# A change to a kernel

A Trainium2 kernel in raw Bass. Each change is traced through the code before it is run; then its result is given, and at the end why.

## The inputs

From the reference program:

~~~python
D_MODEL = 1024
BATCH = 1
SEQ = 256
DEPTH = 2
N_HEADS = 16
HEAD_DIM = D_MODEL // N_HEADS
CONV_WIDTH = 31
D_FF = ((8 * D_MODEL // 3) + 127) // 128 * 128
N_EXPERTS = 8
TOP_K = 2
Q_BLOCK = 128
EPS = 1e-6
N_A_LAYERS = (DEPTH + 1) // 2
N_B_LAYERS = DEPTH - N_A_LAYERS
N_DENSE = (DEPTH + 1) // 2
N_MOE = DEPTH // 2
FORGET_BIAS_MEAN = 2.0
DEPTH_2 = 1
HEAD_DIM_2 = 64
MIX_WIDTH = D_MODEL
ATT_HEADS = 8
GDN_HEADS = 8
ATT_WIDTH = ATT_HEADS * HEAD_DIM_2
GDN_WIDTH = GDN_HEADS * HEAD_DIM_2
MOBA_BLOCK = 256
MOBA_TOPK = 3
MOBA_QCHUNK = 32
GDN_CHUNK = 64
CONV_WIDTH_2 = 4
D_FF_2 = 4 * D_MODEL
REL_BUCKETS = 32
REL_MAX_EXACT = 16
REL_MAX_DIST = 128
IN_SIZES = [ATT_WIDTH, ATT_WIDTH, ATT_WIDTH, 3 * GDN_WIDTH, GDN_WIDTH, GDN_HEADS, GDN_HEADS]
IN_COLS = sum(IN_SIZES)
_drawn_inputs = setup_inputs
def setup_inputs(seed=0):
    out = dict(first_inputs(seed))
    for name, value in second_inputs(seed + 1).items():
        if name != "x":
            out[name + "_2"] = value
    return out
def setup_inputs(seed=0):
    import zlib
    import numpy as np
    out = dict(_drawn_inputs(seed))
    spreads = {}
    factors = {}
    for name, (base, spread) in spreads.items():
        noise = np.random.default_rng([zlib.crc32(name.encode()), seed]).standard_normal(out[name].shape)
        drawn = base * np.exp(spread * noise) if base else spread * noise
        out[name] = __import__('jax').numpy.asarray(drawn.astype(out[name].dtype))
    for name, factor in factors.items():
        out[name] = (out[name] * factor).astype(out[name].dtype)
    return out
~~~

## The kernel

This version passes the check below. Parts that the changes do not touch are left out, as marked.

~~~python
from contextlib import ExitStack
import numpy as np
import concourse.bass as bass
from concourse import mybir
F32 = mybir.dt.float32
I32 = mybir.dt.int32
F32R = mybir.dt.float32r
ALU = mybir.AluOpType
ACT = mybir.ActivationFunctionType
AX = mybir.AxisListType.X
P = 128
D = 1024
SEQ = 256
TT = SEQ // P
DC = D // P
EPS = 1e-6
NEG = -1e30
HEADS = 16
# ... lines 19 to 22 left out
EXPERTS = 8
# ... lines 24 to 33 left out
BY, FROM = 4, 32
ROUNDS = -(-TAPS // BY)
SLOTS = 6
UNIT = 4096
N_WIN, N_WOUT, N_FFN, N_Q, N_KV, N_O = 4, 2, 17, 2, 4, 2
NATIVE = N_WIN + 1
# ... lines 40 to 51 left out
CONST = {n: i * P for i, n in enumerate(CONST_NAMES)}
# ... lines 53 to 60 left out
N_CONST = TOKENS + TT
VEC = {}
N_VEC = 0
for _name, _n in [("mix0", DC), ("ffn0", DC), ("mix1", DC), ("kv", DC), ("b_in", 2 * DC),
# ... lines 65 to 108 left out
class Banks:
    def __init__(self, full, free):
        self.full, self.free, self.uses, self.at, self.next = full, free, [0] * 8, {}, 0
    def add(self, name):
        b = self.next
        self.at[name] = (b, self.uses[b])
        self.uses[b] += 1
        self.next = (b + 1) % 8
    def add_at(self, name, b):
        self.at[name] = (b, self.uses[b])
        self.uses[b] += 1
class Pair:
    def __init__(self, hi, lo, lo_order="cs"):
        self.hi = hi.rearrange("p (c t s) -> p c t s", t=TT, s=P)
        if lo_order == "cs":
            self.lo = lo.rearrange("p (c t s) -> p c t s", t=TT, s=P)
        else:
            self.lo = lo.rearrange("p (t c s) -> p c t s", t=TT, s=P)
def build(nc, dr, out, dbg=None):
    with ExitStack() as ctx:
        def sb(name, cols, dt=F32):
            return ctx.enter_context(nc.sbuf_tensor(name, [P, cols], dt))
        sems = {}
        def S(name):
            if name not in sems:
                sems[name] = ctx.enter_context(nc.semaphore(name))
            return sems[name]
        def sb2(name, cols):
            with nc.sbuf_tensor(name, [P, cols], F32) as plain:
                pass
            return plain, sb(name + "_r", cols, F32R)
        with nc.sbuf_tensor("ring", [P, SLOTS * UNIT], F32) as ring:
            pass
        raw = sb("raw", RAW * UNIT)
# ... lines 143 to 150 stand in the diff
        f3, f3_r = sb2("f3", 2048)
        g1 = sb("g1", 2048)
        gb = sb("gb", 2 * D)
        cst = sb("cst", N_CONST)
        vec = sb("vec", N_VEC)
        nar = sb("nar", N_NARROW)
        row = sb("row", N_ROW)
        ss = sb("ss", 16)
        mid, mid_r = sb2("mid", 512)
# ... lines 160 to 162 left out
        ps = [ctx.enter_context(nc.psum_tensor(f"ps{b}", [P, 512], F32)) for b in range(8)]
        X = x_t[:, :].rearrange("p (t d) -> p t d", t=TT)
        H = h_t[:, :].rearrange("p (t d) -> p t d", t=TT)
        HT = ht_t[:, :].rearrange("p (c s) -> p c s", c=DC)
        OTS = [ht_t[:, :].rearrange("p (t d) -> p t d", t=TT), f3[:, 0:1024].rearrange("p (t d) -> p t d", t=TT)]
# ... lines 168 to 173 left out
        pre = Banks([S(f"full{b}") for b in range(8)], [S(f"free{b}") for b in range(8)])
        post = Banks(pre.full, pre.free)
        def plan_norm(B, u):
            for j in range(4):
                B.add(("T", u, j))
        def plan_attention(B, a, heads):
            turn = {"n": B.next}
            def in_turn(name):
                B.add_at(name, turn["n"] % 6)
                turn["n"] += 1
            for h in range(heads + 3):
# ... lines 185 to 188 left out
                if h >= 3 and (h - 3) % 4 == 0:
                    B.add_at(("O", a, (h - 3) // 4), 6 + (h - 3) // 4 % 2)
# ... lines 191 to 203 left out
            pre.add(("gate", i))
            pre.add(("a", i))
        for i in CONV_PE:
            pre.add(("cv", i))
        pre.add(("hk",))
        pre.add(("mu",))
# ... lines 210 to 230 stand in the diff
            pre.add_at(("wo", tt, c), b)
        pre.next = (pre.next + 4) % 8
        plan_norm(pre, 3)
        spare = [b for b in range(4) if b not in [pre.at[("T", 3, j)][0] for j in range(4)]] + [0, 1, 2]
        pre.add_at(("rows_lg",), spare[0])
        pre.add_at(("logits",), spare[1])
        pre.add_at(("pos",), spare[2])
        post.uses = list(pre.uses)
# ... lines 239 to 241 left out
        post.add_at(("rows_ab",), post.at[("g", 1)][0])
        for tt in range(TT):
# ... lines 244 to 250 left out
        for tt in range(TT):
            post.add(("v2", tt))
        post.add(("gT",))
        for tt, j in ((0, 0), (0, 1), (0, 2), (1, 0)):
            post.add(("tm", tt, j))
        post.add_at(("tm", 1, 1), post.at[("gcum",)][0])
        post.add_at(("tm", 1, 2), post.at[("gT",)][0])
        post.next = post.at[("tm", 0, 0)][0]
        plan_attention(post, 1, GH)
        for n, tt in (("QT", 0), ("QDT", 0), ("KK", 0), ("QT", 1), ("QDT", 1),
                      ("KK", 1), ("QK", 0), ("C0", 0), ("QK", 1), ("C0", 1)):
# ... lines 262 to 269 left out
        for tt in range(TT):
            for q in range(2):
                post.add(("UW", tt, q))
        for name in (("B", 0), ("B", 1), ("T", 1), ("B", 2), ("T", 2), ("QA", 3), ("QA", 1), ("QA", 2)):
# ... lines 274 to 281 left out
        for tt in range(TT):
            post.add(("og", tt))
        plan_norm(post, 7)
        for i in range(FT2 // 2):
            post.add_at(("up", i), (i + post.at[("T", 7, 3)][0] + 1) % 4)
        for tt in range(TT):
            for c in range(2):
                post.add_at(("mlp", tt, c), 4 + 2 * tt + c)
        def opened(pe, B, name):
            b, k = B.at[name]
            if k:
                pe.wait_ge(B.free[b], k)
            return ps[b]
        def closed(B, name, ins):
            ins.then_inc(B.full[B.at[name][0]], 1)
        def filled(eng, B, name):
            b, k = B.at[name]
            eng.wait_ge(B.full[b], k + 1)
            return ps[b]
        def let_go(B, name, ins):
            b, k = B.at[name]
            ins.then_inc(B.free[b], 1)
            return B.free[b], k + 1
        class Chain:
            def __init__(self, eng, name):
                self.eng, self.sem, self.n = eng, S(name), 0
            def __call__(self, ins):
                self.n += 1
                ins.then_inc(self.sem, 1)
                self.eng.wait_ge(self.sem, self.n)
            def go(self, ins):
                self.n += 1
                ins.then_inc(self.sem, 1)
            def join(self, back=0):
                if self.n - back > 0:
                    self.eng.wait_ge(self.sem, self.n - back)
        ATH = big_r[:, 0:1024].rearrange("p (b f s) -> p b f s", b=2, f=2)
        ATL = big_r[:, 1024:2048].rearrange("p (b f s) -> p b f s", b=2, f=2)
        PRF = big[:, 2048:3072].rearrange("p (b n) -> p b n", b=2)
        SGF = big[:, 3072:4096].rearrange("p (b n) -> p b n", b=2)
        ROWS = {1: f2[:, 0:SEQ], 2: big[:, 3072:3072 + SEQ]}
        ROWS_Q = big[:, 3072 + SEQ:3072 + 2 * SEQ]
        GATE = f2[:, 512:1024].rearrange("p (b n) -> p b n", b=2)
        UPS = f2[:, 1024:1536].rearrange("p (b n) -> p b n", b=2)
# ... lines 326 to 331 stand in the diff
        MA = Pair(ht_r[:, 0:1024], ht_r[:, 1024:2048])
        MG = Pair(f3_r[:, 1024:2048], f2_r[:, 0:1024])
        UPAD = SEQ + TAPS - 1
        U = big[:, 0:DC * UPAD].rearrange("p (c s) -> p c s", c=DC)
        CV = big[:, DC * UPAD:DC * UPAD + DC * SEQ].rearrange("p (c s) -> p c s", c=DC)
        SQ = f1[:, :].rearrange("p (c s) -> p c s", c=DC)
        CVB = f3[:, :].rearrange("p (c s) -> p c s", c=DC)
# ... lines 339 to 342 left out
        DIAG = [t[:, k * FROM:(k + 1) * FROM] for t in (f1, h_t) for k in range(2048 // FROM)]
# ... lines 344 to 354 left out
        KT, KTO = (t[:, :].rearrange("p (c s) -> p c s", s=SEQ) for t in (f1, g1))
        HKBS = [t[:, 1024:2048].rearrange("p (h s) -> p h s", s=SEQ) for t in (f1, f3)]
        HTGH = f1_r[:, 0:1024].rearrange("p (c s) -> p c s", s=P)
        HTGL = f1_r[:, 1024:2048].rearrange("p (c s) -> p c s", s=P)
        XG = h_t[:, 0:1024].rearrange("p (c n) -> p c n", c=DC)
# ... lines 360 to 366 left out
        ATEH = f2_r[:, 0:1024].rearrange("p (b n) -> p b n", b=2)
# ... lines 368 to 380 left out
        KB = h_t[:, 0:1024].rearrange("p (t n) -> p t n", t=TT)
        QD = h_t[:, 1024:2048].rearrange("p (t n) -> p t n", t=TT)
        SQQ = big[:, 6272:7296].rearrange("p (t n) -> p t n", t=TT)
        VR = ht_t[:, :].rearrange("p (t h n) -> p t h n", t=TT, n=2 * DH)
        KD = f2[:, 0:1024].rearrange("p (t n) -> p t n", t=TT)
        ZS = f2[:, 1024:2048].rearrange("p (t n) -> p t n", t=TT)
        QDT = f1[:, 0:1024].rearrange("p (a s) -> p a s", s=SEQ)
# ... lines 388 to 396 left out
        UW = h_t[:, :].rearrange("p (t h n) -> p t h n", t=TT, n=2 * DH)
# ... lines 398 to 405 left out
        M2 = h_t[:, :].rearrange("p (t d) -> p t d", t=TT)
# ... lines 407 to 441 left out
        def _(sp):
            first = slice(CONST["ident"], N_CONST)
            sp.dma_start(X[:, 0, :], dr["x"][0:P, :]).then_inc(S("ld_x0"), 16)
            sp.dma_start(cst[:, first], dr["const"][:, first]).then_inc(S("ld_ident"), 16)
            sp.dma_start(X[:, 1, :], dr["x"][P:SEQ, :]).then_inc(S("ld_x1"), 16)
            sp.dma_start(vec[:, :], dr["vec"]).then_inc(S("ld_vec"), 16)
            def later_loads():
# ... lines 449 to 452 left out
                sp.dma_start(gb[:, 0:D], dr["gains"][0, :].partition_broadcast(P)).then_inc(S("ld_gb0"), 16)
                sp.dma_start(gb[:, D:2 * D], dr["gains"][1, :].partition_broadcast(P)).then_inc(S("ld_gb1"), 16)
# ... lines 455 to 466 left out
            for n in range(N_PRE):
# ... lines 468 to 474 left out
                if n == NATIVE + RAW:
                    sp.wait_ge(S("gb0_used"), 2)
                    sp.dma_start(gb[:, 0:D], dr["gains"][4, :].partition_broadcast(P)).then_inc(S("ld_gb0"), 16)
# ... lines 478 to 487 left out
                dst = slot(k) if n < NATIVE else raw[:, k * UNIT:(k + 1) * UNIT]
                sp.dma_start(dst[:, 0:cols], ws[n, :, 0:cols]).then_inc(S(f"ld_w{k}"), 16)
# ... lines 490 to 513 left out
            sp.dma_start(gb[:, 0:D], dr["gains"][2, :].partition_broadcast(P)).then_inc(S("ld_gb0"), 16)
            for n in range(N_POST):
# ... lines 516 to 520 left out
                if n == 0:
                    for part in range(2):
                        sp.dma_start(half_of(raw, part), ws[POST0, :, part * HALF:(part + 1) * HALF]).then_inc(S(f"ld_e{part}"), 16)
                else:
                    sp.dma_start(raw[:, k * UNIT:(k + 1) * UNIT], ws[POST0 + n, :, :]).then_inc(S(f"ld_b{k}"), 16)
                if n == RAW:
                    sp.wait_ge(S("gb1_used"), 1)
                    sp.dma_start(gb[:, D:2 * D], dr["gains"][3, :].partition_broadcast(P)).then_inc(S("ld_gb1"), 16)
# ... lines 529 to 568 left out
        def _(pool):
            nc.gpsimd.memset(U[:, :, 0:TAPS - 1], 0.0).then_inc(S("pad"), 1)
            nc.gpsimd.memset(wl[:, 0:D].bitcast(F32), 0.0).then_inc(S("pool_steps"), 1)
            pool.wait_ge(S("pool_steps"), 1)
            for n in range(EXPERTS, EXPERTS + 4):
# ... lines 574 to 576 left out
                pool.dma_start(dr["items"][n, :, :], wl[:, 0:D].bitcast(F32)).then_inc(S("pool_moved"), 16)
            pool.wait_ge(S("ld_gb0"), 16)
            pool.wait_ge(S("silu_y"), 8)
            for tt in range(TT):
                nc.gpsimd.tensor_tensor(X[:, tt, :], X[:, tt, :], gb[:, 0:D], ALU.add).then_inc(S("gb0_used"), 1)
# ... lines 582 to 618 left out
            pool.dma_start(LIST, dr["list"].rearrange("a p k -> p a k")).then_inc(S("pool_moved"), 16)
# ... lines 620 to 675 left out
        def highs_act(act, B, u, gname, pair, tiles=range(4), second=False):
            for j in tiles:
                bank = filled(act, B, ("T", u, j))
                if second:
                    act.wait_ge(S("ht_lo"), split_base[u] + 2 * j + 2)
                for c in range(2 * j, 2 * j + 2):
                    src = bank[:, (c % 2) * SEQ:(c % 2 + 1) * SEQ].rearrange("p (t s) -> p t s", t=TT)
                    nc.scalar.activation(pair.hi[:, c], src, ACT.Copy, scale=V(gname, c)).then_inc(S("ht_hi"), 1)
# ... lines 684 to 692 left out
        def transposed(eng, B, u, gains, half):
            for j in range(half, 4, 2):
# ... lines 695 to 706 left out
                eng.sem_inc(B.free[B.at[("T", u, j)][0]], 1)
# ... lines 708 to 711 left out
        def lows_dve(dve, B, u, gname, pair, tiles=range(4), second=False, final=True):
            base = split_base[u] + DC * second
            for j in tiles:
                bank = filled(dve, B, ("T", u, j))
                dve.wait_ge(S("ht_hi"), base + 2 * j + 2)
                for c in range(2 * j, 2 * j + 2):
                    src = bank[:, (c % 2) * SEQ:(c % 2 + 1) * SEQ].rearrange("p (t s) -> p t s", t=TT)
                    nc.vector.scalar_tensor_tensor(pair.lo[:, c], src, V(gname, c), pair.hi[:, c].bitcast(F32),
                                                   ALU.mult, ALU.subtract).then_inc(S("ht_lo"), 1)
                if j > tiles[0] and final:
                    dve.wait_ge(S("ht_lo"), base + 2 * j)
                    dve.sem_inc(B.free[B.at[("T", u, j - 1)][0]], 1)
            if final:
                dve.wait_ge(S("ht_lo"), base + 2 * tiles[-1] + 2)
                dve.sem_inc(B.free[B.at[("T", u, tiles[-1])][0]], 1)
# ... lines 727 to 745 left out
        def pay(ins):
            if owed:
                ins.then_inc(S(owed.pop()), 1)
            return ins
# ... lines 750 to 766 left out
        def half_pe(pe, B, u, half):
            pe.wait_ge(S("x_cols"), cols_before[u] + 2 * half + 2)
            for j in (2 * half, 2 * half + 1):
                bank = opened(pe, B, ("T", u, j))
                for c in range(2 * j, 2 * j + 2):
                    for tt in range(TT):
                        o = (c % 2) * SEQ + tt * P
                        ins = pay(nc.tensor.transpose(bank[:, o:o + P], X[:, tt, c * P:(c + 1) * P], C("ident")))
                closed(B, ("T", u, j), ins)
# ... lines 776 to 778 left out
        def add_columns(dve, B, name, c):
            for tt in range(TT):
                bank = filled(dve, B, (name, tt, c))
                dst = X[:, tt, c * 512:(c + 1) * 512]
                s, k = let_go(B, (name, tt, c), nc.vector.tensor_tensor(dst, dst, bank[:, :], ALU.add))
# ... lines 784 to 789 left out
        def rows_dve(dve, ch, u):
            bank = filled(dve, pre, ("R", u))
            ch(nc.vector.tensor_copy(ROWS[u], bank[:, 0:SEQ]))
            if u == 2:
                ch(nc.vector.tensor_scalar(ROWS_Q, ROWS[u], DH ** -0.5, None, ALU.mult))
            dve.sem_inc(pre.free[pre.at[("R", u)][0]], 1)
# ... lines 796 to 814 left out
        def quarter(a, part):
            return a[:, part * HALF // 2:(part + 1) * HALF // 2]
        def high_pre(act, quarter_of=None):
            h = todo["high_pre"] if quarter_of == 0 else count("high_pre")
            n, part = pre_unit(h)
# ... lines 820 to 823 left out
            if quarter_of is None:
                nc.scalar.activation(half_of(wh, h % SPLIT), half_of(raw, 2 * k + part), ACT.Copy).then_inc(S("p_high"), 1)
            else:
                nc.scalar.activation(quarter(half_of(wh, h % SPLIT), quarter_of), quarter(half_of(raw, 2 * k + part), quarter_of),
                                     ACT.Copy).then_inc(S("p_high" if quarter_of else "p_quarter"), 1)
        def low_pre(dve, quarter_of=None):
            h = todo["low_pre"] if quarter_of == 0 else count("low_pre")
            n, part = pre_unit(h)
# ... lines 832 to 835 left out
            if quarter_of is not None:
                k = 2 * ((n - N_PRE) % RAW) + part
# ... lines 838 to 841 left out
            nc.vector.tensor_tensor(half_of(wl, h % SPLIT), half_of(raw, 2 * ((n - N_PRE) % RAW) + part),
                                    half_of(wh, h % SPLIT).bitcast(F32), ALU.subtract).then_inc(S("p_split"), 1)
        def high_post(act):
            h = count("high_post")
            n, part = h // 2, h % 2
# ... lines 847 to 851 left out
            nc.scalar.activation(half_of(wh, h % SPLIT), half_of(raw, 2 * (n % RAW) + part), ACT.Copy).then_inc(S("b_high"), 1)
        def low_post(dve):
            h = count("low_post")
            n, part = h // 2, h % 2
            dve.wait_ge(S("b_high"), h + 1)
            nc.vector.tensor_tensor(half_of(wl, h % SPLIT), half_of(raw, 2 * (n % RAW) + part),
                                    half_of(wh, h % SPLIT).bitcast(F32), ALU.subtract).then_inc(S("b_split"), 1)
        def ffn_act(act):
            table_for(act, ACT.Silu)
            for s in range(FT // 2):
                for i in (2 * s, 2 * s + 1):
                    act.wait_ge(S("f_gate"), i + 1)
                    nc.scalar.activation(SGF[:, i % 2, 0:SEQ], GATE[:, i % 2, :], ACT.Silu).then_inc(S("f_silu"), 1)
                    if i < FT - 1:
                        high_pre(act)
                    act.wait_ge(S("f_prod"), i + 1)
# ... lines 868 to 884 stand in the diff
                                            ALU.subtract).then_inc(S("f_at"), 1)
                if 0 < s < FT // 2 - 1:
                    low_pre(dve)
        def two(a):
            return a.rearrange("p f s -> p (f s)")
        def mlp_act(act):
            for s in range(FT2 // 2):
# ... lines 892 to 900 left out
                if s in (2, 3):
                    nc.scalar.activation(f1[:, 0:D], X[:, s - 2, :], ACT.Square, scale=D ** -0.5,
# ... lines 903 to 954 left out
        def item_output(act, i, done, c):
            act.wait_ge(S("e_used"), i * HALVES + SPLIT)
            act.wait_ge(S("e_gs"), i + 1)
            nc.scalar.activation(YS[:, c * 512:(c + 1) * 512], ps[4 + c][:, :], ACT.Copy, scale=GS).then_inc(S(done), 1)
        def gathered(t, half):
            return t[:, 4 * half:4 * half + 4, :].rearrange("p c s -> p (c s)")
        def gather_act(act, misc, half, bank=ps[7]):
            act.wait_ge(S("e_misc"), misc)
            nc.scalar.activation(gathered(HTGH, half), bank[:, :], ACT.Copy).then_inc(S("e_hh"), 1)
        def gather_low(dve, n, half, bank=ps[7]):
# ... lines 965 to 967 left out
        def mix_act(act, name):
            for tt in range(TT):
                for c in range(2):
                    bank = filled(act, post, (name, tt, c))
                    at = tt * D + c * 512
                    nc.scalar.activation(ht_t[:, at:at + 512], bank[:, :], ACT.Square, scale=D ** -0.5,
# ... lines 974 to 1035 left out
        def by_pairs_act(act, n, tt):
            bank = filled(act, post, (n, tt))
            dst = {"KT": KTt[:, tt], "QT": QTt[:, tt], "QDT": QDT[:, :, tt * P:(tt + 1) * P]}[n]
            let_go(post, (n, tt), nc.scalar.activation(dst, bank[:, :].rearrange("p (a s) -> p a s", s=P), ACT.Copy))
        def scan_act(act, ch):
# ... lines 1041 to 1055 left out
            for c, dst in ((0, ST[1]), (1, BU[1]), (2, BU[2])):
                bank = filled(act, post, ("B", c))
                ins = nc.scalar.activation(dst, states(bank[:, 0:256]), ACT.Copy)
# ... lines 1059 to 1077 left out
        def _(act):
# ... lines 1079 to 1084 left out
            for i in range(DC):
# ... lines 1086 to 1090 left out
                if i == 0:
                    act.wait_ge(pre.full[pre.at[("T", 0, 3)][0]], 1)
                    for k in range(BY):
                        part = slice(k * FROM, (k + 1) * FROM)
                        ch(nc.scalar.activation(UNIT_BY[part], C("ident")[part, part], ACT.Copy))
# ... lines 1096 to 1112 left out
            nc.scalar.activation(MUV, bank[:, 0:SEQ], ACT.Sqrt, scale=1.0 / D, bias=cst[:, EPSCOL:EPSCOL + 1]).then_inc(S("ln_root"), 1)
# ... lines 1114 to 1117 left out
                act.wait_ge(S("ln_y"), i + 1)
                nc.scalar.activation(HT[:, i, :], CV[:, i, :], ACT.Silu, scale=V("ln_g", i),
                                     bias=V("ln_b", i)).then_inc(S("silu_y"), 1)
            for i in range(DC):
                act.wait_ge(S("silu_y"), i + 1)
                nc.scalar.activation(HTW.hi[:, i], HT[:, i, :].rearrange("p (t s) -> p t s", t=TT), ACT.Copy).then_inc(S("wo_hi"), 1)
            high_pre(act)
# ... lines 1125 to 1134 stand in the diff
            high_pre(act)
            highs_act(act, pre, 2, "mix1", HTQ, (0, 1))
            roots_act(act, 2, 2)
            highs_act(act, pre, 2, "mix1", HTQ, (2, 3))
            high_pre(act)
            highs_act(act, pre, 2, "kv", HTK, range(4), True)
            for n in range(4):
# ... lines 1142 to 1164 left out
            for tt in range(TT):
# ... lines 1166 to 1168 left out
                nc.scalar.activation(H[:, tt, :], X[:, tt, :], ACT.Square, scale=D ** -0.5,
# ... lines 1170 to 1178 left out
            for half in range(2):
                gather_act(act, half + 1, half, ps[6 + half])
# ... lines 1181 to 1185 left out
            with act.Fori(0, n_items) as i:
                def silu(s):
                    w = 512 if s < 5 else 256
                    act.wait_ge(S("e_gu"), i * 11 + (2 * s + 1))
                    nc.scalar.activation(SG[:, s % 2, 0:w], ps[s % 2][:, 0:w], ACT.Silu).then_inc(S("e_silu"), 1)
                def tile_t(s):
                    w = 512 if s < 5 else 256
                    act.wait_ge(S("e_tr"), i * 6 + (s + 1))
                    nc.scalar.activation(ATEH[:, s % 2, 0:w], ps[6][:, 0:w], ACT.Copy).then_inc(S("e_ath"), 1)
# ... lines 1195 to 1220 left out
                gather_act(act, i * 2 + (2 + 1), 0, ps[0])
                gather_act(act, i * 2 + (2 + 2), 1, ps[2])
# ... lines 1223 to 1228 left out
            for c in range(2):
                item_output(act, n_items, "last_out", c)
                if c == 0:
                    act.wait_ge(S("last_full"), 1)
                    nc.scalar.activation(PTX, ps[7][:, 0:SEQ], ACT.Copy).then_inc(S("last_out"), 1)
# ... lines 1234 to 1254 left out
        def attention_dve(dve, ch, B, a, heads, base, beside=None):
# ... lines 1256 to 1403 left out
        def per_head(a, tt=None):
# ... lines 1405 to 1487 left out
        def scaled(dve, ch, h):
# ... lines 1489 to 1502 left out
            tt, part = h // 3, h % 3
# ... lines 1504 to 1518 left out
        def scan_dve(dve, ch):
# ... lines 1520 to 1588 left out
            for tt in range(TT):
                dve.wait_ge(S("o_sq"), tt + 1)
                ch(nc.vector.tensor_reduce(TMP[0][:, tt, :], by_dim(OSQ[:, tt, :]), AX, ALU.add))
# ... lines 1592 to 1594 left out
                bank = ps[post.at[("o", tt)][0]]
# ... lines 1596 to 1610 left out
        def _(dve):
# ... lines 1612 to 1623 left out
            def taps(i):
                for t in range(TAPS):
                    acc = (CV, CVB)[t % 2][:, i, :]
                    src, w = U[:, i, t:t + SEQ], vec[:, VEC["w_dw"] + t * DC + i:VEC["w_dw"] + t * DC + i + 1]
                    if t >= 2:
                        ch.join(1)
                    if t == 0:
                        ch.go(nc.vector.tensor_scalar(acc, src, w, V("b_dw", i), ALU.mult, ALU.add))
                    elif t == 1:
                        ch.go(nc.vector.tensor_scalar(acc, src, w, None, ALU.mult))
                    else:
                        ch.go(nc.vector.scalar_tensor_tensor(acc, src, w, acc, ALU.mult, ALU.add))
                ch.join()
# ... lines 1637 to 1652 left out
            for i in range(DC):
                nc.vector.scalar_tensor_tensor(CV[:, i, :], bank[:, 0:SEQ], -1.0 / D, CV[:, i, :], ALU.mult,
# ... lines 1655 to 1663 left out
                dve.wait_ge(S("wo_hi"), i + 1)
                nc.vector.tensor_tensor(HTW.lo[:, i], HT[:, i, :].rearrange("p (t s) -> p t s", t=TT), HTW.hi[:, i].bitcast(F32),
                                        ALU.subtract).then_inc(S("wo_lo"), 1)
            low_pre(dve)
            low_pre(dve)
            dve.wait_ge(S("nar_high"), 1)
            nc.vector.tensor_tensor(nl[:, :], nar[:, 0:WR], NH.bitcast(F32), ALU.subtract).then_inc(S("nar_low"), 1)
# ... lines 1671 to 1684 stand in the diff
            add_columns(dve, pre, "ffd", 1)
            low_pre(dve)
            lows_dve(dve, pre, 2, "mix1", HTQ, (2, 3), final=False)
            roots_dve(dve, ch, 2)
            low_pre(dve)
            rows_dve(dve, ch, 2)
            lows_dve(dve, pre, 2, "kv", HTK, range(4), True)
# ... lines 1692 to 1700 left out
            let_go(pre, ("f",), nc.vector.tensor_tensor(FA[0:HEADS, 0, :], bank[0:HEADS, 0:SEQ], ROWS[2][0:HEADS, :], ALU.mult))
# ... lines 1702 to 1708 left out
            for c in range(2):
                for tt in range(TT):
                    bank = filled(dve, pre, ("v", tt, c))
                    ins = nc.vector.tensor_scalar(f2[:, tt * D + c * 512:tt * D + (c + 1) * 512], bank[:, :], ss[:, 6 + tt:7 + tt], None, ALU.mult)
# ... lines 1713 to 1722 left out
            for c in range(2):
                for tt in range(TT):
                    bank = filled(dve, pre, ("wo", tt, c))
                    dst = X[:, tt, c * 512:(c + 1) * 512]
                    s, k = let_go(pre, ("wo", tt, c), nc.vector.tensor_tensor(dst, dst, bank[:, :], ALU.add))
# ... lines 1728 to 1733 left out
            for tt in range(TT):
                root(dve, ch, tt, 3)
                dve.wait_ge(S("ld_gb0"), 32)
                nc.vector.scalar_tensor_tensor(H[:, tt, :], X[:, tt, :], ss[:, 6 + tt:7 + tt], gb[:, 0:D], ALU.mult,
                                               ALU.mult).then_inc(S("h_ready"), 1)
            route(dve, ch)
            for half in range(2):
                gather_low(dve, half + 1, half, ps[6 + half])
            n_items = dve.value_load(nit[0:1, 0:1], min_val=EXPERTS, max_val=EXPERTS + 3)
            with dve.Fori(0, n_items) as i:
                def product(s):
# ... lines 1745 to 1747 left out
                    up = ps[2 + s % 2][:, 0:w] if s < 5 else ps[1][:, w:2 * w]
# ... lines 1749 to 1753 left out
                def tile_low(s):
                    w = 512 if s < 5 else 256
                    dve.wait_ge(S("e_ath"), i * 6 + (s + 1))
                    nc.vector.tensor_tensor(ATEL[:, s % 2, 0:w], ps[6][:, 0:w], ATEH[:, s % 2, 0:w].bitcast(F32),
# ... lines 1758 to 1782 left out
                gather_low(dve, i * 2 + 3, 0, ps[0])
                gather_low(dve, i * 2 + 4, 1, ps[2])
# ... lines 1785 to 1791 left out
            for r in range(4):
                tt, c = r // 2, r % 2
                dve.wait_ge(S("last_full"), r + 2)
                dst = X[:, tt, c * 512:(c + 1) * 512]
                nc.vector.tensor_tensor(dst, dst, ps[r][:, :], ALU.add).then_inc(S("last_added"), 1)
# ... lines 1797 to 1800 left out
            for tt in range(TT):
                root(dve, ch, tt, 4)
                nc.vector.scalar_tensor_tensor(X[:, tt, :], X[:, tt, :], ss[:, 6 + tt:7 + tt], gb[:, D:2 * D],
# ... lines 1804 to 1806 left out
            norm_dve(dve, ch, post, 5, 5, [("pre_mix", HT1)])
# ... lines 1808 to 1812 left out
            lows_dve(dve, post, 7, "pre_mlp", HT1)
# ... lines 1814 to 1818 left out
        def _(pe):
# ... lines 1820 to 1828 left out
            def used(sem="used"):
                assert not owed
                owed.append(sem)
            def keep_busy(B, name, n, used=False, ident_only=False):
                if used:
                    b, k = B.at[name]
                    pe.wait_ge(B.free[b], k + 1)
                    bank = ps[b]
                else:
                    bank = opened(pe, B, name)
                for k in range(n):
                    ins = nc.tensor.matmul(bank[:, :], ident, X[:, 0, 0:512] if ident_only else cst[:, 0:512], start=True, stop=True)
                    if k == 0:
                        pay(ins)
            def half_unit_of(B):
                h = count("half_pre" if B is pre else "half_post")
                pe.wait_ge(S("p_split" if B is pre else "b_split"), h + 1)
                return half_of(wh, h % SPLIT), half_of(wl, h % SPLIT)
            def half_used(B):
                used("p_used" if B is pre else "b_used")
            def three(bank, xh, xl, h, l, start, stop, skip=False):
                first = nc.tensor.matmul(bank, xh, h, start=start, stop=False, skip_group_check=skip)
                nc.tensor.matmul(bank, xh, l, start=False, stop=False, skip_group_check=skip)
                return first, nc.tensor.matmul(bank, xl, h, start=False, stop=stop, skip_group_check=skip)
            def lows_ready(u, c, g=0):
                pe.wait_ge(S("ht_lo"), split_base[u] + DC * g + c + 1)
            def features(B, name, pair, ready=None):
                h, l = (t.rearrange("p (c n) -> p c n", c=DC) for t in half_unit_of(B))
                bank = opened(pe, B, name)
                for i in range(2):
                    o = bank[:, i * SEQ:(i + 1) * SEQ].rearrange("p (t s) -> p t s", t=TT)
                    for c in range(DC):
                        if ready and i == 0:
                            ready(c)
                        first, ins = three(o, h[:, c, i * P:(i + 1) * P], l[:, c, i * P:(i + 1) * P], pair.hi[:, c], pair.lo[:, c],
                                           c == 0, c == DC - 1)
                        if i == 0 and c == 0:
# ... lines 1866 to 1871 stand in the diff
                for tt in range(TT):
                    ins = pay(nc.tensor.matmul(bank[:, tt * P:(tt + 1) * P], ss[:, 6 + tt:7 + tt].to_broadcast([P, P]), ident, start=True, stop=True))
                closed(pre, ("R", u), ins)
            def first_features(u, names, pair):
                units = {}
                def part(n, half):
                    if half == 0:
                        units[n] = tuple(t.rearrange("p (c n) -> p c n", c=DC) for t in half_unit_of(pre))
                        opened(pe, pre, names[n])
                    h, l = units[n]
                    bank = ps[pre.at[names[n]][0]]
                    for i in range(2):
                        o = bank[:, i * SEQ:(i + 1) * SEQ].rearrange("p (t s) -> p t s", t=TT)
                        for c in range(4 * half, 4 * half + 4):
                            if n == 0 and i == 0:
                                lows_ready(u, c)
                            first, ins = three(o, h[:, c, i * P:(i + 1) * P], l[:, c, i * P:(i + 1) * P], pair.hi[:, c], pair.lo[:, c],
                                               i == 0 and c == 0, c == DC - 1, True)
                            if i == 0 and c % 4 == 0:
                                pay(first)
                    if half:
                        closed(pre, names[n], ins)
                        half_used(pre)
                part(0, 0)
                half_pe(pe, pre, u, 1)
                part(1, 0)
                part(0, 1)
                rows_pe(u)
                part(1, 1)
            def tokens(B, names, pair, c0, begin, end):
                h, l = (t.rearrange("p (c n) -> p c n", c=4) for t in half_unit_of(B))
                for tt in range(TT):
                    bank = opened(pe, B, names[tt]) if begin else ps[B.at[names[tt]][0]]
                    for k in range(4):
                        first, ins = three(bank[:, :], pair.hi[:, c0 + k, tt], pair.lo[:, c0 + k, tt], h[:, k, :], l[:, k, :],
                                           begin and k == 0, end and k == 3)
                        if tt == 0 and k == 0:
                            pay(first)
                    if end:
                        closed(B, names[tt], ins)
                half_used(B)
            def down(B, name, s, steps, between=None):
                h, l = (t.rearrange("p (f n) -> p f n", f=2) for t in half_unit_of(B))
                for a in range(TT):
                    for b in range(2):
# ... lines 1917 to 1919 left out
                        bank = opened(pe, B, (name, tt, c)) if s == 0 else ps[B.at[(name, tt, c)][0]]
                        cols = slice(c * 512, (c + 1) * 512)
                        for f in range(2):
                            tok = slice(tt * P, (tt + 1) * P)
                            first, ins = three(bank[:, :], ATH[:, s % 2, f, tok], ATL[:, s % 2, f, tok], h[:, f, cols], l[:, f, cols],
                                               s == 0 and f == 0, s == steps - 1 and f == 1)
                            if tt == 0 and c == 0 and f == 0:
                                pay(first)
                        if s == steps - 1:
                            closed(B, (name, tt, c), ins)
                half_used(B)
            def feature_tile(B, name, w, src, m=P):
                bank = opened(pe, B, name)
                for c in range(DC):
                    ins = nc.tensor.matmul(bank[0:m, 0:SEQ], w(c), src[:, c, :], start=(c == 0), stop=(c == DC - 1))
                    if c == 0:
                        pay(ins)
                closed(B, name, ins)
                return ins
            def token_tiles(B, name, src, halves=2, last=None):
                for c in range(last or halves):
                    w = unit().rearrange("p (c n) -> p c n", c=DC)
                    for tt in range(TT):
                        key = (name, tt, c) if halves == 2 else (name, tt)
                        bank = opened(pe, B, key)
                        for k in range(DC):
# ... lines 1946 to 1949 left out
                            if k == 0:
                                pay(ins)
# ... lines 1952 to 1962 left out
            def attention_pe(B, a, heads, beside={}):
                qs, PR, PT = QZS[a], PRS[a], PTS[a]
                for h in range(heads + 3):
                    if h < heads:
# ... lines 1967 to 1973 left out
                        else:
                            for lo, hi, q0 in ((0, 256, P), (256, 384, 0)):
                                nk = hi - lo
                                pay(nc.tensor.matmul(bank[:, lo:hi], qs[:, h, q0:q0 + P], KT[:, h // 2, 0:nk], start=True, stop=False))
# ... lines 1978 to 1988 left out
                    if h >= 3:
# ... lines 1990 to 1996 left out
                        bank = opened(pe, B, name) if g % 4 == 0 else ps[B.at[name][0]]
                        vw = D if a == 0 else 512
# ... lines 1999 to 2023 left out
            for u in range(N_WIN):
                for i in range(2):
# ... lines 2026 to 2028 left out
                    elif i == 0:
                        both = unit()
                        w = half_of(both, 0)
                    else:
                        w = half_of(both if u else unit(), 1)
# ... lines 2034 to 2038 left out
            for k, i in enumerate(CONV_PE):
# ... lines 2040 to 2042 left out
                for m in range(ROUNDS):
                    for g in range(BY):
                        ins = nc.tensor.matmul(bank[g * FROM:(g + 1) * FROM, 0:SEQ], DIAG[(k * BY + g) * ROUNDS + m],
                                               SHIFTED[k][:, g, BY * m:BY * m + SEQ], start=m == 0, stop=m == ROUNDS - 1)
                        if m == 0 and g == 0:
                            pay(ins)
# ... lines 2049 to 2065 left out
            for c in range(DC):
                pe.wait_ge(S("squares"), c + 1)
                ins = nc.tensor.matmul(bank[:, 0:SEQ], C("ones"), SQ[:, c, :], start=(c == 0), stop=(c == DC - 1))
            closed(pre, ("var",), ins)
            keep_busy(pre, ("wout", 0, 0), 3)
            token_tiles(pre, "wout", HT, last=1)
            pe.wait_ge(S("wo_lo"), DC)
# ... lines 2073 to 2083 stand in the diff
            pe.wait_ge(S("f_at"), FT)
            down(pre, "ffd", FT // 2 - 1, FT // 2, lambda: half_pe(pe, pre, 2, 0))
            first_features(2, [("q", 0), ("q", 1)], HTQ)
            for n in (2, 3):
                features(pre, ("q", n), HTQ)
            for n in range(4):
                features(pre, ("k", n), HTK, (lambda c: lows_ready(2, c, 1)) if n == 0 else None)
# ... lines 2091 to 2093 left out
            for c in range(DC):
                first, ins = three(bank[0:HEADS, 0:SEQ].rearrange("p (t s) -> p t s", t=TT), wfh[:, c, :], wfl[:, c, :],
                                   HTK.hi[:, c], HTK.lo[:, c], c == 0, c == DC - 1)
                if c == 0:
                    pay(first)
# ... lines 2099 to 2115 left out
            def of_first_heads(c, tt):
                if tt == 0:
                    first_half[c] = [t.rearrange("p (c n) -> p c n", c=4) for t in half_unit_of(pre)]
                h, l = first_half[c]
                bank = opened(pe, pre, ("wo", tt, c))
                for k in range(4):
                    first, _ = three(bank[:, :], HTK.hi[:, k, tt], HTK.lo[:, k, tt], h[:, k, :], l[:, k, :], k == 0, False)
                    if tt == 0 and k == 0:
                        pay(first)
                if tt == TT - 1:
                    half_used(pre)
# ... lines 2127 to 2140 left out
            for c in range(DC):
                pe.wait_ge(S("ht_dve" if c // 2 % 2 else "ht_act"), 4 * ht_count[3] + c // 4 * 2 + c % 2 + 1)
                ins = nc.tensor.matmul(bank[0:EXPERTS, 0:SEQ], wr[:, c, :], HT[:, c, :], start=(c == 0), stop=(c == DC - 1))
                if c == 0:
                    pay(ins)
# ... lines 2146 to 2157 left out
            for n in range(4):
                ins = nc.tensor.matmul(ps[4 + n // 2][:, (n % 2) * SEQ:(n % 2 + 1) * SEQ], PTX[:, 0:P], PTX, start=True, stop=True)
# ... lines 2160 to 2164 left out
            nc.tensor.matmul(bank[:, 0:e8], C("before"), RT[:, 0, :], start=True, stop=True)
            nc.tensor.matmul(bank[:, e8:2 * e8], C("ones"), RT[:, 0, :], start=True, stop=False)
            nc.tensor.matmul(bank[:, e8:2 * e8], C("before"), RT[:, 1, :], start=False, stop=True)
# ... lines 2168 to 2170 left out
            def gather(half, free_from, pg, bank=ps[7]):
# ... lines 2172 to 2174 left out
                for c in range(4 * half, 4 * half + 4):
                    for tt in range(TT):
                        ins = nc.tensor.matmul(bank[:, (c % 4) * P:(c % 4 + 1) * P], H[:, tt, c * P:(c + 1) * P], PG[:, tt, :],
                                               start=tt == 0, stop=tt == 1)
                        if tt == 0:
                            pay(ins)
# ... lines 2181 to 2188 left out
            with pe.Fori(0, n_items) as i:
# ... lines 2190 to 2195 left out
                def product(bank, between=None):
                    n, per = 512, HALF // 512
                    for part in range(DC // per):
# ... lines 2199 to 2203 left out
                        for c in range(per):
                            k = part * per + c
                            first, ins = three(bank[:, 0:n], HTGH[:, k, :], HTGL[:, k, :], h[:, c, :], l[:, c, :],
# ... lines 2207 to 2228 left out
                def down_step(s, between=None):
# ... lines 2230 to 2233 left out
                    for part in range(n // 2):
# ... lines 2235 to 2237 left out
                        for f in range(2):
                            t = 2 * part + f
                            for c in range(2):
                                cols = slice(c * 512, (c + 1) * 512)
                                first, ins = three(ps[4 + c][:, :], ATEH[:, s % 2, t * P:(t + 1) * P],
# ... lines 2243 to 2278 left out
            for c in range(DC):
                first, ins = three(bank[0:2 * GH, 0:SEQ].rearrange("p (t s) -> p t s", t=TT), wabh[:, c, :], wabl[:, c, :],
# ... lines 2281 to 2415 left out
            for h in range(GH):
                first, ins = state_product(("B", 0), 0, h), state_product(("B", 1), 1, h)
# ... lines 2418 to 2422 left out
            for h in range(GH):
                first, ins = state_product(("T", 1), 1, h), state_product(("B", 2), 2, h)
# ... lines 2425 to 2428 left out
            for h in range(GH):
                first, ins = state_product(("T", 2), 2, h), query_product(3, h)
# ... lines 2431 to 2434 left out
            for h in range(GH):
                first, ins = query_product(1, h), query_product(2, h)
# ... lines 2437 to 2472 left out
            for a in range(GH // 2):
                first, ins = from_state(1, 1, a), from_state(2, 0, a)
# ... lines 2475 to 2520 left out
        at = 0
# ... lines 2522 to 2587 left out
        at = VEC["w_by"] + k * BY * ROUNDS
# ... lines 2589 to 2612 left out
def kernel(**inputs):
# ... lines 2614 to 2617 left out
    dr = {k: nc.dram_tensor("in_" + k, a.shape, F32, kind="ExternalInput").ap() for k, a in arrays.items()}
    dr["scratch"] = nc.dram_tensor("scratch", (GH, HK), F32).ap()
    dr["taps"] = nc.dram_tensor("taps", (len(CONV_PE), P, SEQ + TAPS + 1), F32).ap()
    dr["decays"] = nc.dram_tensor("decays", (HEADS, SEQ), F32).ap()
    dr["sums"] = nc.dram_tensor("sums", (2, TT, GH, CHUNK), F32).ap()
    dr["tokens"] = nc.dram_tensor("tokens", (SEQ, D), F32).ap()
    dr["list"] = nc.dram_tensor("list", (EXPERTS + 4, P, 2), F32).ap()
    dr["items"] = nc.dram_tensor("items", (EXPERTS + 4, P, D), F32).ap()
# ... lines 2626 to 2630 left out
~~~

## The check

Each version is built for the chip and then run in the instruction-level simulator with its race detector on. The run must end, and the outputs must be finite and agree with the reference within bounds. A version can fail by a data race, a semaphore race, a deadlock, NaN or inf, wrong values, a read of memory that it has not written, or a refusal by the build. The simulator fills memory that was never written with NaN and refuses most reads of bytes that still belong to an earlier tile.

## Change 1, to the kernel above

~~~diff
--- before.py
+++ after.py
@@ -143,8 +143,8 @@
         wh = sb("wh", SPLIT * HALF, F32R)
         wl = sb("wl", SPLIT * HALF, F32R)
         x_t = sb("x_t", TT * D)
-        h_t, h_r = sb2("h_t", TT * D)
-        ht_t, ht_r = sb2("ht_t", DC * SEQ)
+        both, both_r = sb2("h_ht", TT * D + DC * SEQ)
+        h_t, h_r, ht_t, ht_r = (t[:, at:at + TT * D] for at in (0, TT * D) for t in (both, both_r))
         big, big_r = sb2("big", 8192)
         f1, f1_r = sb2("f1", 2048)
         f2, f2_r = sb2("f2", 2048)
@@ -210,21 +210,25 @@
         pre.add(("var",))
         plan_four(pre, "wout")
         plan_norm(pre, 1)
-        pre.add_at(("R", 1), 4)
+        pre.add_at(("R", 1), pre.at[("T", 1, 0)][0])
+        first_pairs = [(pre.at[("wout", tt, 0)][0], pre.at[("wout", tt, 1)][0]) for tt in range(TT)]
+        first_pairs = list(zip(*first_pairs))
         for i in range(FT):
-            pre.add_at(("ff", i), (i + pre.at[("T", 1, 3)][0] + 1) % 4)
+            for name, b in zip(("fg", "fu"), first_pairs[i] if i < 2 else (2 * (i % 2), 2 * (i % 2) + 1)):
+                pre.add_at((name, i), b)
         for tt in range(TT):
             for c in range(2):
                 pre.add_at(("ffd", tt, c), 4 + 2 * tt + c)
+        pre.next = 0
         plan_norm(pre, 2)
-        idle = [b for b in range(4) if b != pre.at[("T", 2, 0)][0]]
-        pre.add_at(("R", 2), idle[2])
-        for n, b in enumerate((idle[0], idle[1], 7, idle[2])):
+        pre.add_at(("R", 2), 5)
+        for n, b in enumerate((4, 6, 7, 5)):
             pre.add_at(("q", n), b)
-        pre.next = pre.at[("T", 2, 0)][0]
+        pre.next = 0
         for n in range(4):
             pre.add(("k", n))
-        pre.add(("f",))
+        pre.add_at(("f",), 7)
+        pre.next = 0
         plan_four(pre, "v")
         plan_attention(pre, 0, HEADS)
         for tt, c, b in ((0, 0, 6), (0, 1, 5), (1, 0, 4), (1, 1, 7)):
@@ -326,6 +330,8 @@
         DUMP = f2[:, 1024:2048]
         NH = mid_r[:, 0:DC * (HEADS + 2 * GH)]
         HT1 = Pair(ht_r[:, :], h_r[:, :], "tcs")
+        HTF = Pair(ht_r[:, :], h_r[:, :])
+        BOTH = both_r[:, :].rearrange("p (b c s) -> p c b s", b=2, c=DC)
         HTQ = Pair(ht_r[:, :], f1_r[:, :])
         HTW = Pair(f1_r[:, :], f3_r[:, :])
         HTK = Pair(f3_r[:, :], h_r[:, :], "tcs")
@@ -868,17 +874,21 @@
                     nc.scalar.activation(ATH[:, s % 2, i % 2, :], PRF[:, i % 2, 0:SEQ], ACT.Copy).then_inc(S("f_ath"), 1)
                 if 0 < s < FT // 2 - 1:
                     high_pre(act)
-        def ffn_dve(dve):
+        def ffn_dve(dve, ch):
             for s in range(FT // 2):
                 for i in (2 * s, 2 * s + 1):
-                    bank = filled(dve, pre, ("ff", i))
-                    nc.vector.tensor_tensor(GATE[:, i % 2, :], bank[:, 0:SEQ], ROWS[1], ALU.mult).then_inc(S("f_gate"), 1)
-                    ins = nc.vector.tensor_tensor(UPS[:, i % 2, :], bank[:, SEQ:2 * SEQ], ROWS[1], ALU.mult)
-                    s_up, k_up = let_go(pre, ("ff", i), ins)
+                    for name, dst in (("fg", GATE[:, i % 2, :]), ("fu", UPS[:, i % 2, :])):
+                        bank = filled(dve, pre, (name, i))
+                        sem, k = let_go(pre, (name, i), nc.vector.tensor_reduce(dst, bank[:, :].rearrange("p (b s) -> p s b", b=2), AX, ALU.add))
+                        dve.wait_ge(sem, k)
+                        if name == "fg":
+                            nc.vector.tensor_tensor(dst, dst, ROWS[1], ALU.mult).then_inc(S("f_gate"), 1)
+                        else:
+                            ch.go(nc.vector.tensor_tensor(dst, dst, ROWS[1], ALU.mult))
                     if i < FT - 1:
                         low_pre(dve)
                     dve.wait_ge(S("f_silu"), i + 1)
-                    dve.wait_ge(s_up, k_up)
+                    ch.join()
                     nc.vector.tensor_tensor(PRF[:, i % 2, 0:SEQ], UPS[:, i % 2, :], SGF[:, i % 2, 0:SEQ], ALU.mult).then_inc(S("f_prod"), 1)
                     dve.wait_ge(S("f_ath"), i + 1)
                     nc.vector.tensor_tensor(ATL[:, s % 2, i % 2, :], PRF[:, i % 2, 0:SEQ], ATH[:, s % 2, i % 2, :].bitcast(F32),
@@ -1125,10 +1135,10 @@
             high_pre(act)
             nc.scalar.activation(NH, nar[:, 0:WR], ACT.Copy).then_inc(S("nar_high"), 1)
             high_pre(act)
-            highs_act(act, pre, 1, "ffn0", HT1, (0, 1))
+            highs_act(act, pre, 1, "ffn0", HTF, (0, 1))
             high_pre(act)
             roots_act(act, 1, 1)
-            highs_act(act, pre, 1, "ffn0", HT1, (2, 3))
+            highs_act(act, pre, 1, "ffn0", HTF, (2, 3))
             high_pre(act)
             ffn_act(act)
             high_pre(act)
@@ -1671,14 +1681,14 @@
             dve.wait_ge(S("gb0_used"), 2)
             add_columns(dve, pre, "wout", 0)
             low_pre(dve)
-            lows_dve(dve, pre, 1, "ffn0", HT1, (0, 1))
+            lows_dve(dve, pre, 1, "ffn0", HTF, (0, 1))
             add_columns(dve, pre, "wout", 1)
             low_pre(dve)
-            lows_dve(dve, pre, 1, "ffn0", HT1, (2, 3))
+            lows_dve(dve, pre, 1, "ffn0", HTF, (2, 3))
             roots_dve(dve, ch, 1)
             low_pre(dve)
             rows_dve(dve, ch, 1)
-            ffn_dve(dve)
+            ffn_dve(dve, ch)
             low_pre(dve)
             add_columns(dve, pre, "ffd", 0)
             lows_dve(dve, pre, 2, "mix1", HTQ, (0, 1), final=False)
@@ -1866,6 +1876,44 @@
                             pay(first)
                 closed(B, name, ins)
                 half_used(B)
+            def wide(bank, h, l, c, start, stop):
+                first = nc.tensor.matmul(bank[:, :].rearrange("p (b s) -> p b s", b=2), h, BOTH[:, c], start=start, stop=stop,
+                                         skip_group_check=True)
+                return first, nc.tensor.matmul(bank[:, SEQ:2 * SEQ], l, BOTH[:, c, 1], start=False, stop=stop, skip_group_check=True)
+            def gate_and_up(i):
+                h, l = (t.rearrange("p (c n) -> p c n", c=DC) for t in half_unit_of(pre))
+                for g, name in enumerate(("fg", "fu")):
+                    bank = opened(pe, pre, (name, i))
+                    for c in range(DC):
+                        first, ins = wide(bank, h[:, c, g * P:(g + 1) * P], l[:, c, g * P:(g + 1) * P], c, c == 0, c == DC - 1)
+                        if g == 0 and c == 0:
+                            pay(first)
+                    closed(pre, (name, i), ins)
+                half_used(pre)
+            def first_gates_and_ups():
+                units = {}
+                def part(n, half):
+                    if half == 0:
+                        units[n] = tuple(t.rearrange("p (c n) -> p c n", c=DC) for t in half_unit_of(pre))
+                    h, l = units[n]
+                    for g, name in enumerate(("fg", "fu")):
+                        bank = ps[pre.at[(name, n)][0]] if half else opened(pe, pre, (name, n))
+                        for c in range(4 * half, 4 * half + 4):
+                            if n == 0 and g == 0:
+                                lows_ready(1, c)
+                            first, ins = wide(bank, h[:, c, g * P:(g + 1) * P], l[:, c, g * P:(g + 1) * P], c, c == 0, c == DC - 1)
+                            if g == 0 and c % 4 == 0:
+                                pay(first)
+                        if half:
+                            closed(pre, (name, n), ins)
+                    if half:
+                        half_used(pre)
+                part(0, 0)
+                half_pe(pe, pre, 1, 1)
+                part(1, 0)
+                part(0, 1)
+                rows_pe(1)
+                part(1, 1)
             def rows_pe(u):
                 pe.wait_ge(S("r_ready"), u)
                 bank = opened(pe, pre, ("R", u))
@@ -2073,11 +2121,11 @@
             tokens(pre, [("wout", tt, 1) for tt in range(TT)], HTW, 0, True, False)
             half_pe(pe, pre, 1, 0)
             tokens(pre, [("wout", tt, 1) for tt in range(TT)], HTW, 4, False, True)
-            first_features(1, [("ff", 0), ("ff", 1)], HT1)
+            first_gates_and_ups()
             for s in range(FT // 2):
                 for i in (2 * s, 2 * s + 1):
                     if s:
-                        features(pre, ("ff", i), HT1)
+                        gate_and_up(i)
                 if s:
                     pe.wait_ge(S("f_at"), 2 * s)
                     down(pre, "ffd", s - 1, FT // 2)
~~~

### Trace

1. The hunks, in order.
- Allocation: `h_t` and `ht_t` become columns 0:2048 and 2048:4096 of one tensor `both` / `both_r`; the total is unchanged.
- Bank plan: ("R",1) moves to the bank of ("T",1,0). ("ff",i) splits into ("fg",i) and ("fu",i). `pre.next = 0` before norm 2. ("R",2), q, k, f and v get new banks.
- Views: `HTF` (hi in `ht_r`, lo in `h_r`, order "cs") and `BOTH`.
- `ffn_dve`: a `tensor_reduce` per bank releases it, then a multiply by `ROWS[1]`. Touches `f_gate`, `free`, chain `ch`.
- ACT and DVE callers: `HT1` becomes `HTF` for norm 1.
- PE: new `wide`, `gate_and_up`, `first_gates_and_ups`, replacing `features` / `first_features` for the FFN.

2. Views. The generator yields `both[0:2048]`, `both_r[0:2048]`, `both[2048:4096]`, `both_r[2048:4096]`, matching `h_t, h_r, ht_t, ht_r`. `BOTH[:, c, 0]` is columns c·256 to c·256+256 of `h_r`, which is `HTF.lo[:, c]` in "cs" order. `BOTH[:, c, 1]` is `HTF.hi[:, c]`. `highs_act` and `lows_dve` write these as F32R views of `both_r`, the tensor the matmul reads. The step of 2048 elements stays inside the 4096-element row. `HT1` remains defined for norms 5 and 7.

3. Arithmetic of `wide`. The first matmul writes h·lo to columns 0:256 and h·hi to 256:512: 512 outputs, one bank. The second adds l·hi into 256:512. The reduce over b sums h·lo + h·hi + l·hi, the three terms of `three`. At c = 0 `start=True` clears the bits of the bank and the write sets all 512 columns; the Trainium skill, "PSUM — Partial Sum Buffer", states that a later matmul without the first flag then accumulates, and that the last flag changes nothing. Each name has its own bank, so no second start cuts a group. Both matmuls carry `skip_group_check=True`. The values match the old form.

4. Banks around norm 1. The old plan used `idle[0], idle[1], 7, idle[2]` for q0..q3 and `pre.next = ("T",2,0)`, with `idle` the banks of 0..3 other than ("T",2,0). For `idle` to be idle, T2 sat in banks 3,4,5,6; then `idle` = 0,1,2 and bank 7 is free too. So `next` was 3 after norm 1, T1 is in 7,0,1,2, and wout takes the four before: 3,4,5,6 (`plan_four` is left out; only its inner order is unknown). The old `(i + 2 + 1) % 4` giving ff0 = 3, ff1 = 0 agrees. New: R1 = 7; fg0, fu0 = the two ("wout",tt,0) banks; fg1, fu1 = the two ("wout",tt,1) banks; i ≥ 2 alternates (0,1) and (2,3); ffd takes 4..7.

5. Does the first stretch deadlock? PE `part(0,0)` opens the wout c=0 banks, freed by `add_columns(dve, pre, "wout", 0)`, and needs `lows_ready(1, 0..3)` from `lows_dve(... (0, 1))`, which needs only `half_pe(pe, pre, 1, 0)`, issued earlier. `part(1,0)` opens the wout c=1 banks, freed by `add_columns(..., "wout", 1)`, already needed by `half_pe(pe, pre, 1, 1)`. `rows_pe(1)` opens bank 7, freed inside the first `lows_dve` (`final=True`). Per-bank order holds: bank 3 is wout, one of fg0..fu1, then fu3, fu5 and on; bank 7 is T1_0, R1, ffd. No cycle forms.

6. `lows_ready` is only under `n == 0 and g == 0`. `part(1,0)` reads c 0..3, waited in `part(0,0)`. `part(0,1)` waits c 4..7 before `part(1,1)`. `ht_lo` follows the `ht_hi` wait, so the high halves are covered as well.

7. FFN loop. `N_FFN = 17` units give 34 halves: FT + FT/2 = 22 + 11 = 33, so FT = 22. s = 1: PE opens banks 0,1 (T1_1, T1_2, freed by `lows_dve`), then 2 (T1_3) and 3 (freed by the reduce of its first-pair name). It then waits `f_at ≥ 2` and `down(..., 0)` opens 4,5,6 (first-pair names, freed at i = 0,1) and 7 (freed by `rows_dve`). s = 5: i = 10 uses 0,1 after the reduces of i = 8, which need only PE's earlier work. s = 10: i = 20 in 0,1 and i = 21 in 2,3. One `half_unit_of` and one `half_used` per i, as before, so `p_split` and `p_used` counts stand.

8. DVE neighbours. Reduce then multiply on `dst`: `dve.wait_ge(sem, k)` lies between them. `free[b]` reaches k+1 only by this reduce, since `filled` implies PE saw k. The UPS multiply is joined by `ch.join()` before the PRF product. Does the reduce into GATE[i%2] overrun the Silu of i−2? `dve.wait_ge(S("f_silu"), i + 1)` ran in that trip. Does the reduce into UPS[i%2] overrun the product of i−2? DVE waited `f_ath`, which follows `f_prod`. Each reduce has one PSUM input and only DVE reads these banks. `ch.go` keeps `n` in step with the increments.

9. Norm 2. T2 moves to 0..3. `half_pe(pe, pre, 2, 0)` opens 0,1 (freed at i = 20), the second half opens 2,3 (freed at i = 21). The exact order in `down` is left out. q0 opens bank 4, ("ffd",0,0), and q1 bank 6, ("ffd",1,0), both freed by `add_columns(..., "ffd", 0)`. R2 opens 5, freed by `add_columns(..., "ffd", 1)`, before `roots_dve`. q2 takes 7 likewise; q3 takes 5 after `rows_dve(dve, ch, 2)`. k0..k3 open 0..3, freed by `lows_dve(... "kv" ...)`, whose T tiles are all filled earlier. Old k0 likewise waited on ("T",2,0). Planning order per bank equals PE order.

10. Does the shift reach later hard-coded banks? Old: k in 3..6, f in 7, `next` = 0. New: f in 7, `next` = 0, so v, attention and `wo` land where they did. Bank 7's order is ffd, q2, f in both. Only use counts differ, and `opened`, `filled` and `post.uses` derive them from the plan. The readers of q and k are left out. ("hk",), which the hunk does not move, is planned before these changes.

11. Lifetimes. `HTF.lo` occupies the same `h_r` bytes as `HT1.lo`, and the later `HTK.lo` and `HTQ.hi` writes follow T2 fills, issued on PE after the last `gate_and_up`. The Trainium skill, "TensorE: Matmul & The Clock Gate", states that matmuls finish in program order, so `full` on T2 covers those reads.

12. Weighing. No step reached a fault. The riskiest new access is PE reopening the wout banks for fg0..fu1 while R1 takes bank 7; `pe.wait_ge(B.free[b], k)` in `opened`, fed by `let_go` in `add_columns` and the `sem_inc` in `lows_dve`, closes it. Next is the in-place multiply after the reduce, closed by `dve.wait_ge(sem, k)`. The remaining exposure is the build's treatment of the overlapping float32r matmuls. The forecast is a pass.

Verdict before the run: it passes the check (chance of passing: 80 in 100).

### Result

The version passed the check. It also gave the right result on a Trainium2 chip.

## Why change 1 passed

A near version read memory that it had not written, or went out of bounds:

~~~text
RuntimeError: Attempt to read data for sbuf tensor lows_highs (id: 11) accessed memory that's potentially conflicting with
  - h_t_r (line 130, 
~~~

From that version to this one:

~~~diff
--- before.py
+++ after.py
@@ -144,8 +144,6 @@
         wl = sb("wl", SPLIT * HALF, F32R)
         x_t = sb("x_t", TT * D)
-        with nc.sbuf_tensor("lows_highs", [P, TT * D + DC * SEQ], F32R) as lows_highs:
-            pass
-        h_t, h_r = sb2("h_t", TT * D)
-        ht_t, ht_r = sb2("ht_t", DC * SEQ)
+        both, both_r = sb2("h_ht", TT * D + DC * SEQ)
+        h_t, h_r, ht_t, ht_r = (t[:, at:at + TT * D] for at in (0, TT * D) for t in (both, both_r))
         big, big_r = sb2("big", 8192)
         f1, f1_r = sb2("f1", 2048)
@@ -334,5 +332,5 @@
         HT1 = Pair(ht_r[:, :], h_r[:, :], "tcs")
         HTF = Pair(ht_r[:, :], h_r[:, :])
-        BOTH = lows_highs[:, :].rearrange("p (b c s) -> p c b s", b=2, c=DC)
+        BOTH = both_r[:, :].rearrange("p (b c s) -> p c b s", b=2, c=DC)
         HTQ = Pair(ht_r[:, :], f1_r[:, :])
         HTW = Pair(f1_r[:, :], f3_r[:, :])
~~~

The weakest place is the new read in `wide`. One operand, `BOTH[:, c]`, spans the low half (in `h_r`) and the high half (in `ht_r`) with a step of 2048 elements, so both halves must lie in one tensor, written under the name the matmul reads.

`both, both_r = sb2("h_ht", TT * D + DC * SEQ)` provides that. `h_r` and `ht_r` are slices of `both_r`; `lows_dve` and `highs_act` write `HTF.lo` and `HTF.hi` through them; and `BOTH = both_r[:, :].rearrange(...)` reads the same tensor. `lows_ready(1, c)` orders those writes before the first reads.

The near version kept `h_t` and `ht_t` as two allocations and built `BOTH` on `lows_highs`, a tensor released at once and laid over them. No hunk printed writes under that name: the lows go to `h_t_r`. The message reports a read of `lows_highs` conflicting with `h_t_r`, likely the first matmul of `wide`, whose b = 0 block is those bytes.

The deciding rule comes from the message: the simulator refused a read through `lows_highs` of bytes that it ties to `h_t_r`. Shared bytes alone are not refused: `sb2` lays `both_r` over the released `both`, and this version passed. The message does not say that the values would be wrong, and no chip run of the near version is shown.

The trace in hindsight. Steps 1 and 10 disagree. Step 1 says that f and v get new banks; by the banks inferred in step 4, f is in 7 and v starts from `next` = 0 in both plans, as step 10 says, so step 1 is wrong there.

Step 2 decided it: "write these as F32R views of `both_r`, the tensor the matmul reads". Step 12 ranked bank reuse as riskier than this read.

Step 4 inferred banks (T1 in 7,0,1,2; wout in 3..6) with `plan_four` and part of the `pre` plan left out. Step 7 inferred FT = 22 from `N_FFN = 17`; 22 + 11 = 33 halves fit in 34. Steps 9 and 10 rested on left-out lines of `down` and the readers of q and k.

The result settles the doubt of step 12: the build accepted the overlapping float32r matmuls, and the chip gave the right result.

To carry over. When a change makes one operand span two buffers that were separate allocations, check that both are slices of a single tensor and that the writers and the new reader all go through that tensor's name.
